# A change to a kernel

A Trainium2 kernel in raw Bass. Each change is traced through the code before it is run; then its result is given, and at the end why.

## The inputs

From the reference program:

~~~python
D_MODEL = 1024
BATCH = 1
SEQ = 256
DEPTH = 1
DEC_BATCH = 8
DEC_SEQ = 4
PAST_LEN = 2048
PAGE_SIZE = 128
D_PLE = 256
MIX_A = D_MODEL // 2
MIX_B = D_MODEL - MIX_A
H_A = 4
DV_A = MIX_A // H_A
DK_A = DV_A // 2
H_B = 4
DV_B = MIX_B // H_B
DK_B = DV_B
N_EXPERTS = 32
TOP_K = 4
D_FF = D_MODEL
SWIGLU_LIMIT = 7.0
SWIGLU_ALPHA = 1.702
CHUNK = 64
EXPERT_BLOCK = 128
LN_EPS = 1e-5
NORM_EPS = 1e-6
LB_FLOOR = 1e-20
DEEPNORM_ALPHA = (2 * DEPTH) ** 0.25
DEEPNORM_BETA = (8 * DEPTH) ** -0.25
SPLIT_SIZES = (H_A * DK_A, H_A * DK_A, MIX_A, MIX_A, H_A, H_A, H_B * DK_B, H_B * DK_B, MIX_B, MIX_B)
N_IN = sum(SPLIT_SIZES)
SPLIT_POINTS = tuple(int(s) for s in np.cumsum(SPLIT_SIZES)[:-1])
kernel_name = 'mlstm_hgrn2_moe_deepnorm_step'
~~~

The reference program's inputs, by name, type and shape:

~~~text
x_prompt: float32 [1, 256, 1024]
x_sample: float32 [8, 4, 1024]
state_mlstm_C: float32 [1, 8, 4, 64, 128]
state_mlstm_n: float32 [1, 8, 4, 64]
state_mlstm_m: float32 [1, 8, 4]
state_hgrn_S: float32 [1, 8, 4, 128, 128]
p_prompt: float32 [1, 1, 256, 256]
p_sample: float32 [1, 8, 4, 256]
ln_in_g: float32 [1024]
ln_in_b: float32 [1024]
w_in: float32 [1, 1024, 3592]
mlstm_ig_bias: float32 [1, 4]
mlstm_fg_bias: float32 [1, 4]
mlstm_norm_g: float32 [1, 512]
hgrn_lb_logits: float32 [1, 512]
hgrn_norm_g: float32 [1, 512]
w_out: float32 [1, 1024, 1024]
ln1_g: float32 [1, 1024]
ln1_b: float32 [1, 1024]
w_router: float32 [1, 1024, 32]
b_router: float32 [1, 32]
w_gate: float32 [1, 32, 1024, 1024]
b_gate: float32 [1, 32, 1024]
w_up: float32 [1, 32, 1024, 1024]
b_up: float32 [1, 32, 1024]
w_down: float32 [1, 32, 1024, 1024]
b_down: float32 [1, 32, 1024]
w_ple_gate: float32 [1, 1024, 1024]
w_ple_proj: float32 [1, 256, 1024]
ln2_g: float32 [1, 1024]
ln2_b: float32 [1, 1024]
~~~

## The kernel

This version passes the check below. Parts that the changes do not touch are left out, as marked.

~~~python
from contextlib import ExitStack
import numpy as np
import concourse.bass as bass
from concourse import mybir
F32 = mybir.dt.float32
BF16 = mybir.dt.bfloat16
I32 = mybir.dt.int32
U32 = mybir.dt.uint32
U8 = mybir.dt.uint8
ALU = mybir.AluOpType
ACT = mybir.ActivationFunctionType
AX_X = mybir.AxisListType.X
P = 128
D = 1024
KT = D // P
NP, NSEQ, TS = 256, 8, 4
NS = NSEQ * TS
QW = D // 4
NT = NP + NS
TILES = [(0, P), (P, P), (NP, NS)]
H = 4
DKA, DV = 64, 128
NE, TOPK = 32, 4
DPLE = 256
BLK = 64
NPAIR = NE // 2
NXP = (NT * TOPK - 1) // BLK // 2 + 1
NEXTRA = 2 * NXP
NBLK = NE + NEXTRA
CHUNKS = [BLK * c for c in range(1, -(-NT // BLK))]
ALPHA = 2.0 ** 0.25
LN_EPS, NORM_EPS, LB_FLOOR = 1e-5, 1e-6, 1e-20
PLE_PAIR0, PLE_LAST = 5, 14
BIAS_PAIR = 3
UNITS = [(0, (0,)), (0, (1,)), (1, (0,)), (1, (1,)), (2, (0, 1))]
ROUTE_BANKS = (7, 2, 0)
ROW_BANKS, KEY_BANKS = (7, 2), (5, 6)
V_BANKS = ((6, 7, 5), (2, 3, 2))
RANK_BANK, STAT_BANK = 4, 3
FIRST_BANKS = (6, 4, 2)
LAST_UNITS, LAST_BANKS = (0, 2, 1, 3, 4), (6, 7, 4, 5, 0)
CB_BANKS = (6, 7, 6, 7, 6)
GATHERS = NPAIR - 2
LIMIT, SWIGLU_ALPHA = 7.0, 1.702
LEVELS = [1, 2, 4, 8, 16, 32, 64]
RING = 12
W_GROUPS = [2056, 1544, 0, 512, 2568, 1024, 3080]
IF_TILE, VW = 8, 129
V_B = 4 * VW
IF_COL = 1536
IN_SLOTS = 4 * len(W_GROUPS)
# ... lines 52 to 58 stand in the diff
STAGES = [(p, w) for p in range(NPAIR - 2) for w in range(3)] + \
         [(LAST - 1, 0), (LAST - 1, 1), (LAST, 0), (LAST, 1), (LAST - 1, 2), (LAST, 2)]
CF_IDENT, CF_SAME, CF_QUARTER, CF_FIRST = 0, 128, 256, 260
CF_ONES, CF_TRI, CF_HEAD, CF_PMOD, CF_IOTA, CF_SEQ, CF_TRI4 = 260, 388, 516, 1028, 1156, 1220, 1228
CF_SEQH = 1356
CF_W = 1388
C_UNITS = [(0, 0), (0, 1), (1, 0), (1, 1)]
S_UNITS = [(0, 0), (1, 0), (2, 0), (3, 0), (0, 1), (1, 1), (2, 1), (3, 1)]
STATE_BANKS = (6, 7, 2)
def constant_arrays():
    p = np.arange(P)[:, None]
    t = np.arange(P)[None, :]
    f = np.zeros((P, CF_W), np.float32)
    f[:, CF_IDENT:CF_IDENT + P] = p == t
    f[:, CF_ONES:CF_ONES + P] = 1.0
    f[:, CF_TRI:CF_TRI + P] = t >= p
    for h in range(H):
        f[h, CF_HEAD + h * P:CF_HEAD + (h + 1) * P] = 1.0
    f[:, CF_PMOD:CF_PMOD + BLK] = p % NE
    f[:, CF_IOTA:CF_IOTA + BLK] = np.arange(BLK)
    f[:, CF_SEQ:CF_SEQ + NSEQ] = (p % NS // TS) == np.arange(NSEQ)
    for h in range(H):
        f[h * NS:(h + 1) * NS, CF_SEQH + h * NSEQ:CF_SEQH + (h + 1) * NSEQ] = f[h * NS:(h + 1) * NS, CF_SEQ:CF_SEQ + NSEQ]
    f[:, CF_SAME:CF_SAME + P] = p % NS == t % NS
    f[:, CF_TRI4:CF_TRI4 + P] = t % NS >= p
    f[:, CF_QUARTER:CF_QUARTER + 4] = p // NS == np.arange(4)
    m = np.zeros((P, 2 + len(LEVELS), P), np.float32)
    m[:, 0] = p == t
    for n, half in enumerate(LEVELS):
        m[:, 1 + n] = (p // (2 * half) == t // (2 * half)) & (p % (2 * half) < half) & (t % (2 * half) >= half)
    s, u = p % NS, t[:, 0:NS]
    for n in range(3):
        m[:, 1 + len(LEVELS), n * NS:(n + 1) * NS] = m[s[:, 0], n, 0:NS]
    m[:, 1 + len(LEVELS), 3 * NS:4 * NS] = (u >= s) & (s // TS == u // TS)
    return f, m.reshape(P, -1)
class Steps:
    def __init__(self, eng, sem):
        self.eng, self.sem, self.n = eng, sem, 0
    def __call__(self, ins):
        self.n += 1
        ins.then_inc(self.sem, 1)
        self.eng.wait_ge(self.sem, self.n)
def trunk_step(nc, a, o):
    w_in = a["w_in"][0].rearrange("(kt p) n -> p kt n", p=P)
    w_out = a["w_out"][0].rearrange("(kt p) n -> kt p n", p=P)
# ... lines 104 to 109 stand in the diff
    p_src = [a["p_prompt"][0, 0, 0:P, :], a["p_prompt"][0, 0, P:NP, :],
             a["p_sample"].rearrange("l b t d -> (l b t) d")]
    y_dst = [o[0][0, 0:P, :], o[0][0, P:NP, :], o[1].rearrange("b t d -> (b t) d")]
    with ExitStack() as ctx:
        place = {}
        free = [-(-nc.sbuf_base // 32) * 32]
        def sb(name, shape, dt=F32):
            size = {F32: 4, I32: 4, U32: 4, BF16: 2, U8: 1}[dt]
            for n in shape[1:]:
                size *= n
            place[name] = (free[0], free[0] + size)
            free[0] += -(-size // 32) * 32
            return nc.alloc_sbuf_tensor_at(name, shape, dt, offset=place[name][0])
        def over(name, shape, first, skip, until, dt=F32):
            at, size = place[first][0] + skip, {F32: 4, BF16: 2}[dt]
            for n in shape[1:]:
                size *= n
            assert at + size <= place[until][1], (name, at + size - place[until][1])
            return nc.alloc_sbuf_tensor_at(name, shape, dt, offset=at)
        class Semaphores(dict):
            def __missing__(self, name):
                self[name] = ctx.enter_context(nc.semaphore(name))
                return self[name]
        S = Semaphores()
        slot_full = [S[f"slot_full{n}"] for n in range(RING)]
        more_full = [S[f"more_full{n}"] for n in range(2)]
        ring = sb("ring", [P, RING, D])
        xs, xq = sb("xs", [P, 2, D]), sb("xq", [P, QW])
        lnq, ln_q = sb("lnq", [P, 4, 6]), sb("ln_q", [P, 2, QW])
        ln_g, ln_b = sb("ln_g", [P, D]), sb("ln_b", [P, D])
        xT = sb("xT", [P, KT, NT])
        cf = sb("cf", [P, CF_W])
        masks = sb("masks", [P, (2 + len(LEVELS)) * P], U8)
        eps = sb("eps", [P, 4])
        lns = sb("lns", [P, 3, 2, 6])
        gb_rows, gb, shift = sb("gb_rows", [2 * KT, P]), sb("gb", [P, 2 * KT]), sb("shift", [P, 4])
        mv = sb("mv", [P, 3, 4])
        w_if = sb("w_if", [P, KT, 2 * H])
        w_r = sb("w_r", [P, KT, NE])
        br = sb("br", [P, NE])
        G = sb("G", [P, H, NT])
        KB, QB = sb("KB", [P, H, NT]), sb("QB", [P, H, NT])
        GB, OA = sb("GB", [P, H, NT]), sb("OA", [P, H, NT])
        QK = sb("QK", [P, 4, NT])
        T = [sb("T0", [P, H, NT])]
        EM = sb("EM", [P, H, NT])
        T += [sb(f"T{n}", [P, H, NT]) for n in (1, 2, 3)]
        V = sb("V", [P, 2, V_B + H * DV])
        Vs = sb("Vs", [P, 2, VW])
        AB, ABs = sb("AB", [P, H, 3, P]), sb("ABs", [P, NS])
        AA, AAs = sb("AA", [P, H, 3, P]), sb("AAs", [P, NS])
        S0 = sb("S0", [P, NSEQ, H, DV])
        C0 = sb("C0", [P, NSEQ, 2, DV])
        n0 = sb("n0", [P, 2, NSEQ])
        rows = sb("rows", [H, 6, NT])
        r_bias = sb("r_bias", [H, 2])
        m0 = sb("m0", [H, 1 + NSEQ])
        r_start = sb("r_start", [H, 1 + NSEQ])
        cols = sb("cols", [P, 2, 3, H])
        colsq = sb("colsq", [P, 3])
        kd_s = sb("kd_s", [P, H, NS])
        KBq, KAq = sb("KBq", [P, DV]), sb("KAq", [P, DKA])
        sums, fac = sb("sums", [P, 18]), sb("fac", [P, 18])
        den, den2 = sb("den", [P, 9]), sb("den2", [P, 9])
        inter = sb("inter", [P, 2, NS + NSEQ])
        decB = sb("decB", [P, H, NSEQ])
        qg = sb("qg", [P, H, NS])
        qn = sb("qn", [P, H, NS])
        r_int = sb("r_int", [H, NS + NSEQ])
        gains = sb("gains", [P, 2, H])
        lb = sb("lb", [P, 6, H])
        logit = sb("logit", [P, NE])
        top_v = sb("top_v", [P, 3, 8])
        top_i = sb("top_i", [P, 3, 8], U32)
        top_f = sb("top_f", [P, 3, 8])
        neg_v = sb("neg_v", [P, 3])
        gsum = sb("gsum", [P, 3])
        gate = sb("gate", [P, 3, TOPK])
        oneh = sb("oneh", [P, 3, TOPK, NE])
        pick = sb("pick", [P, 3, NE])
        ex = sb("ex", [P, 4, NE])
        row_of = sb("row_of", [P, 3, NE + 1])
        gate_of = sb("gate_of", [P, 3, NE + 1])
        blk_e = sb("blk_e", [P, NBLK])
        blk_ei, blk_ci = sb("blk_ei", [P, NBLK], I32), sb("blk_ci", [P, NBLK], I32)
        pT = sb("pT", [P, DPLE // P, NT])
        n_exti = sb("n_exti", [P, 1], I32)
        bias3, gates_T = sb("bias3", [3 * NE, 2, D], BF16), sb("gates_T", [NE, NT])
        sel = [sb(f"sel{n}", [3 * NE, 2, BLK], BF16) for n in range(2)]
        xb_s = sb("xb_s", [3 * NS, D], BF16)
        n_old = nc.alloc_sbuf_tensor_at("n_old", [P, H * DKA], F32, offset=place["xb_s"][0])[3 * NS:3 * NS + NSEQ, :]
        ident_b, ident_s = sb("ident_b", [P, P], BF16), sb("ident_s", [3 * NS, NS], BF16)
        w_rq = over("w_rq", [P, KT, NE], "masks", 0, "masks")
        ext = over("ext", [P, NEXTRA, NE], "rows", 4 * 4 * NT, "rows")
        sel2 = nc.alloc_sbuf_tensor_at("sel2", [NE, D], BF16, offset=place["T2"][0])
        def view(buf, start, size):
            flat = buf[:, :, :].rearrange("p a b -> p (a b)") if len(buf.shape) == 3 \
                else buf[:, :, :, :].rearrange("p a b c -> p (a b c)")
            return flat[:, start:start + size]
        reset = OA
        va_T = view(AA, 0, H * NT).rearrange("p (h t) -> p h t", h=H)
        ib_T = EM
        qi_w, qg_w = T[3], QB
        UA, UB = view(EM, 0, 9 * DV), view(T[1], 0, 9 * DV)
        HA, HB = T[2], T[3]
        VBA, VBB = over("VBA", [P, NSEQ * DV], "rows", 0, "rows")[:, :], view(QB, 0, NSEQ * DV)
        KBt = view(AB, 0, 2 * 512).rearrange("p (i n) -> p i n", i=2)
        KAt = view(AA, 0, 2 * 256).rearrange("p (i n) -> p i n", i=2)
        sp_s, cp_s, np_s = view(T[3], 0, 512), view(T[3], 512, 256), view(T[3], 768, H * DKA)[0:1, :]
        p_in = view(V, 0, 3 * DPLE).rearrange("p (i d) -> p i d", i=3)
        more = [nc.alloc_sbuf_tensor_at(f"more{n}", [P, 2, D], F32, offset=place[b][0]) for n, b in enumerate(("ln_g", "xT"))]
        once = [nc.alloc_sbuf_tensor_at(f"once{n}", [P, 2, D], F32, offset=place[b][0] + skip)
                for n, (b, skip) in enumerate((("T1", 0), ("V", 0), ("S0", 0), ("S0", 8 * D), ("C0", 0)))]
        assert place["T2"][1] - place["T1"][0] >= 8 * D and place["V"][1] - place["V"][0] >= 8 * D
        assert place["ln_b"][1] - place["ln_g"][0] >= 8 * D and place["xT"][1] - place["xT"][0] >= 8 * D
        ln2_g, ln2_b = over("ln2_g", [P, D], "S0", 0, "S0"), over("ln2_b", [P, D], "S0", 4 * D, "S0")
        x1, x1q = over("x1", [P, 2, D], "G", 20480, "EM"), over("x1q", [P, QW], "G", 28672, "EM")
        rest_q = over("rest_q", [P, QW], "G", 29696, "EM")
        rests = over("rests", [P, 2, D], "G", 12288, "EM")
        xb = over("xb", [P, 2, 3, D], "G", 0, "EM", BF16)
        xbq = over("xbq", [P, 3, QW], "G", 32768, "EM", BF16)
        xTe = [over("xTe0", [P, KT, 4 * BLK], "G", 12288, "EM"), over("xTe1", [P, KT, 4 * BLK], "V", 0, "V")]
        xT4 = over("xT4", [P, KT, 4, NS], "T3", 0, "T3")
        g_s = over("g_s", [P, D], "G", 20480, "EM")
        h_s = over("h_s", [P, D], "G", 24576, "EM")
        hTe = over("hTe", [P, KT, 2 * BLK], "G", 28672, "EM")
        hTe_last = over("hTe_last", [P, KT, 2 * BLK], "G", 12288, "EM")
        y_s = over("y_s", [P, D], "G", 32768, "EM")
        GT = [over(f"GT{n}", [P, NT], "AB", 1152 * n, "AB") for n in range(3)]
        OH = over("OH", [P, 3, 4 * BLK], "AA", 3072, "AA", BF16)
        GW = over("GW", [P, 3, 2 * BLK], "AA", 0, "AA")
        xT2 = over("xT2", [P, KT, NT], "T1", 0, "T2")
        ple = over("ple", [P, 3, D], "S0", 8 * D, "C0")
        ple_w = [over("ple_w0", [P, D], "C0", 4 * D, "C0"), over("ple_w1", [P, D], "T3", 0, "T3")]
        ps = ctx.enter_context(nc.psum_tensor("ps", [P, 8, 512], F32))
        def place_of(t):
            return FIRST[t] if t < len(FIRST) else (t - len(FIRST)) % NWIDE
        def wide(t):
            n = place_of(t)
# ... lines 249 to 255 stand in the diff
                return 16
            earlier = len(range(2 * n, PRE, RING)) if n < 6 else 0
            return 16 * (earlier + 1 + ((t - NONCE) // NWIDE if t >= len(FIRST) else 0))
        def by_row(t):
            return t.rearrange("r (k p) -> r p k", k=KT)
        def by_step(t):
            return t.rearrange("r (p k) -> r k p", k=KT)
        def tokens(i):
            return xs[:, i, :] if i < 2 else xq[:, :]
        def normed(i):
            return x1[:, i, :] if i < 2 else x1q[:, :]
        ident = cf[:, CF_IDENT:CF_IDENT + P]
        ones = cf[:, CF_ONES:CF_ONES + P]
        tri = cf[:, CF_TRI:CF_TRI + P]
        iota = cf[:, CF_IOTA:CF_IOTA + NE]
        seq_of = cf[:, CF_SEQ:CF_SEQ + NSEQ]
        def head_row(h, n=P):
            return cf[0:H, CF_HEAD + h * P:CF_HEAD + h * P + n]
        def mask(n):
            return masks[:, n * P:(n + 1) * P]
        def mask_q(n):
            return masks[:, (1 + len(LEVELS)) * P + n * NS:(1 + len(LEVELS)) * P + (n + 1) * NS]
        def quarter(h):
            return slice(NS * h, NS * h + NS)
        def state_of(n):
            if n < len(C_UNITS):
                g, q = C_UNITS[n]
                return C0[:, 4 * q:4 * q + 4, g, :]
            h, q = S_UNITS[n - len(C_UNITS)]
            return S0[:, 4 * q:4 * q + 4, h, :]
        def scores(buf, part=P):
            return buf[0:part, :, 0:3:2, :]
        def flat(buf):
            return buf[:, :, :].rearrange("p h t -> p (h t)")
        def value(i, n):
            c, w = (n * VW, VW) if n < H else (V_B + (n - H) * DV, DV)
            return V[:, i, c:c + w]
        def state_bank(n):
            return STATE_BANKS[n % 3]
        def windows(buf):
            return buf.rearrange("p h (b m) -> p h b m", b=NSEQ)[:, :, :, 0:TS]
        num_a = ps[:, 4:8, 0:2 * VW].rearrange("p b (q v) -> p b q v", v=VW)
        num_b = ps[:, 3:6, :].rearrange("p b n -> p (b n)")[:, 0:9 * DV]
        def columns(i, half, bank):
            if i < 2:
                return [(ps[:, bank, :], slice(half * 512, (half + 1) * 512))]
            return [(ps[NS * q:NS * q + NS, bank, 0:256], slice(q * 256, (q + 1) * 256)) for q in (2 * half, 2 * half + 1)]
        def out_bank(i, half):
            return 2 * i + half if i < 2 else 4
        def first_xT(i, q):
            t0, r = TILES[i]
            for c in range(4):
                k = 4 * q + c if i < 2 else 2 * c + q
                yield k, xT[:, k, t0:t0 + r], ps[:, FIRST_BANKS[i] + q, c * r:c * r + r]
        NLV = 2 + len(LEVELS)
        LVL_TILE = {10: 0, 11: 1, 13: 2, 14: 3, 15: 4, 16: 5, 17: 6, 18: 7, 19: 8}
        NPROJ = 29
        rows_iota = cf[:, CF_IOTA:CF_IOTA + BLK]
        block = ctx.enter_context(nc.Block())
        @block.sync
        def _(sp):
            used = [0]
            for i in range(2):
                sp.dma_start(xs[:, i, :], x_src[i]).then_inc(S[f"x_in{i}"], 16)
            for q, x in enumerate(quarters(x_src[2])):
                sp.dma_start(xq[q * NS:(q + 1) * NS, :], x).then_inc(S["x_in2"], 16)
            sp.dma_start(cf[:, 0:CF_FIRST], a["const_f"][:, 0:CF_FIRST]).then_inc(S["ident_in"], 16)
            for n, v in enumerate(("ln_in_g", "ln_in_b")):
                sp.dma_start(gb_rows[n * KT:(n + 1) * KT, :], a[v].rearrange("(k p) -> k p", k=KT)).then_inc(S["ident_in"], 16)
            def wide_free(t, j=None):
                if t < len(FIRST):
                    n = FIRST[t]
                    if n == 6:
                        return sp.wait_ge(S["x_norm"], 6)
                    if n == 7:
                        return sp.wait_ge(S["router_mm"], 3)
                    if n == 8:
                        return sp.wait_ge(S["out_mm"], 6)
                    if n == 9:
                        return sp.wait_ge(S["st_mm"], 2)
                    if n == 10 or n == 11:
                        return sp.wait_ge(S[f"s_out{n - 10}"], 16)
                    if n == 12:
                        return sp.wait_ge(S["c_out"], 16 * H)
                    return sp.wait_ge(S["slots_used"], range(2 * n + 1, PRE, RING)[-1] + 1)
                before = t - NWIDE if t >= len(FIRST) + NWIDE else FIRST.index(place_of(t))
                stage, n = divmod(before, KT)
                if n >= KT - 2:
                    p, w = STAGES[stage] if stage < len(STAGES) else (NPAIR, stage - len(STAGES))
                    sem, count, per = S[("gate_mm", "up_mm", "y_mm")[w]], 4 * (p + 1), 4
                else:
                    sem, count, per = S["slots_used"], PRE + stage * (KT - 2) + n + 1, USED_PER
                sp.wait_ge(sem, count if j is None else j * per + count)
            def ring_load(src, split):
                n, s = used[0], used[0] % RING
                if n >= RING:
                    sp.wait_ge(S["slots_used"], n - RING + 1)
                dst = ring[:, s, :].rearrange("p (k n) -> p k n", k=2) if split else ring[:, s, :]
                sp.dma_start(dst, src).then_inc(slot_full[s], 16)
                used[0] += 1
            for n, c0 in enumerate(W_GROUPS):
                if n == 1:
                    sp.dma_start(cf[:, CF_FIRST:], a["const_f"][:, CF_FIRST:]).then_inc(S["const_in"], 16)
                    for v, dst in (("ln_in_g", ln_g), ("ln_in_b", ln_b)):
                        sp.dma_start(dst[:, :], a[v].partition_broadcast(P)).then_inc(S["ln1_in"], 16)
                for q in range(4):
                    ring_load(w_in[:, 2 * q:2 * q + 2, c0:c0 + 512], True)
            for k in range(KT):
                ring_load(w_out[k], False)
# ... lines 365 to 370 stand in the diff
                for t, (w, k, q) in enumerate((w, k, q) for w in range(3) for k in range(KT // 2) for q in range(2)):
                    t += NPAIR * PER
                    wide_free(t, j)
                    sp.dma_start(wide(t).rearrange("p k n -> p (k n)"),
                                 w_ex[w][bass.ds(e[q], 1), k, :, :].rearrange("e p n -> p (e n)")
                                 ).then_inc(wide_sem(t), 16)
            sp.wait_ge(S["pos_ok"], 1)
            extra = sp.value_load(n_exti[0:1, 0:1], min_val=0, max_val=NXP)
            with sp.If(extra > 0):
                with sp.Fori(0, NXP) as j:
                    with sp.If(extra > j):
                        e = [sp.value_load(blk_ei[0:1, bass.ds(j * 2 + (NE + q), 1)], min_val=0, max_val=NE - 1)
                             for q in range(2)]
                        extra_weights(j, e)
            for i, (_, r) in enumerate(TILES):
                sp.wait_ge(S["x_norm"], 7 + i)
                if i < 2:
                    sp.dma_start(y_dst[i], xs[:, i, :]).then_inc(S["y_out"], 16)
                else:
                    for q, y in enumerate(quarters(y_dst[2])):
                        sp.dma_start(y, xq[q * NS:(q + 1) * NS, :]).then_inc(S["y_out"], 16)
            sp.wait_ge(S["y_out"], 16 * 6)
        @block.gpsimd
        def _(pool):
            pool.wait_ge(S["ident_in"], 48)
            with nc.allow_non_contiguous_dma(reason="small vectors laid out by partition"):
                pool.dma_start(lb[:, 0, :], a["hgrn_lb_logits"][0].rearrange("(h d) -> d h", d=P)).then_inc(S["vec_in"], 16)
                pool.dma_start(gains[:, 0, :], a["mlstm_norm_g"][0].rearrange("(h d) -> d h", d=P)).then_inc(S["vec_in"], 16)
                pool.dma_start(gains[:, 1, :], a["hgrn_norm_g"][0].rearrange("(h d) -> d h", d=P)).then_inc(S["vec_in"], 16)
                pool.dma_start(r_bias[:, 0:1], a["mlstm_ig_bias"].rearrange("l h -> h l")).then_inc(S["vec_in"], 16)
                pool.dma_start(r_bias[:, 1:2], a["mlstm_fg_bias"].rearrange("l h -> h l")).then_inc(S["vec_in"], 16)
                pool.dma_start(m0[:, 1:1 + NSEQ], a["state_mlstm_m"][0].rearrange("b h -> h b")).then_inc(S["vec_in"], 16)
                pool.dma_start(w_if[:, :, :], w_in[:, :, IF_COL:IF_COL + 2 * H]).then_inc(S["vec_in"], 16)
                pool.wait_ge(S["ln_var"], 1)
                for n, name in enumerate(("b_gate", "b_up")):
                    pool.dma_start(view(T[n], 0, D)[0:NE, :], a[name][0]).then_inc(S["early_in"], 16)
                pool.dma_start(flat(T[3]), a["const_m"]).then_inc(S["early_in"], 16)
                for i, (_, r) in enumerate(TILES):
                    pool.dma_start(p_in[0:r, i, :], p_src[i]).then_inc(S["early_in"], 16)
                pool.wait_ge(S["slots_used"], 8)
                pool.dma_start(n_old, a["state_mlstm_n"][0].rearrange("b h d -> b (h d)")).then_inc(S["state_in"], 16)
                for h in range(H):
                    g, hh = h // 2, h % 2
                    pool.dma_start(C0[64 * hh:64 * hh + 64, :, g, :],
                                   a["state_mlstm_C"][0, :, h].rearrange("b d v -> d b v")).then_inc(S["state_in"], 16)
                pool.dma_start(S0[:, :, :, :].rearrange("p b h v -> p (b h) v"),
                               a["state_hgrn_S"][0].rearrange("b h d v -> d (b h) v")).then_inc(S["state_in"], 16)
                pool.dma_start(w_r[:, :, :], a["w_router"][0].rearrange("(p kt) n -> p kt n", p=P)).then_inc(S["router_in"], 16)
                pool.dma_start(br[:, :], a["b_router"][0].partition_broadcast(P)).then_inc(S["router_in"], 16)
                pool.wait_ge(S["setup"], 2)
                pool.dma_start(ln_g[:, :], a["ln1_g"][0].partition_broadcast(P)).then_inc(S["ln2_in"], 16)
                pool.dma_start(ln_b[:, :], a["ln1_b"][0].partition_broadcast(P)).then_inc(S["ln2_in"], 16)
            pool.wait_ge(S["rows_ok"], 1)
            with nc.allow_non_contiguous_dma(reason="small states laid out by partition"):
                pool.dma_start(o[4][0].rearrange("b h -> h b"), rows[:, 3, NP - 1:NP]).then_inc(S["m_out"], 16)
                pool.dma_start(o[8][0].rearrange("b h -> h b"), rows[:, 3, NP + TS - 1:NT:TS]).then_inc(S["m_out"], 16)
            pool.wait_ge(S["lvl_mm"], 8)
            nc.gpsimd.memset(qi_w[:, :, :], 0.0).then_inc(S["qi_zero"], 1)
            pool.wait_ge(S["mix_ok"], NLV)
            pool.wait_ge(S["qg_ok"], 1)
            nc.gpsimd.memset(qg_w[:, :, :], 0.0).then_inc(S["qi_zero"], 1)
            pool.wait_ge(S["qi_zero"], 2)
            nc.gpsimd.tensor_copy(windows(qg_w), qg[:, :, :].rearrange("p h (b t) -> p h b t", b=NSEQ)).then_inc(S["qgw_ok"], 1)
            def spread_values(dst, src):
                return nc.gpsimd.tensor_tensor(dst.rearrange("p (b v) -> p b v", b=NSEQ),
                                               src.unsqueeze(1).to_broadcast([P, NSEQ, DV]),
                                               seq_of.unsqueeze(2).to_broadcast([P, NSEQ, DV]), ALU.mult)
            pool.wait_ge(S["v_ok"], 3)
            pool.wait_ge(S["rbc_mm"], H)
            pool.wait_ge(S["m_out"], 32)
            spread_values(VBA, Vs[:, 0, 0:DV]).then_inc(S["vb_ok"], 1)
            pool.wait_ge(S["vec_in"], 16 * 7)
            for j in range(H):
                if j == 2:
                    pool.wait_ge(S["inter_ok"], 1)
                    pool.wait_ge(S["qn_ok"], 1)
                    pool.wait_ge(S["numA_mm"], 2)
                    nc.gpsimd.tensor_tensor(C0[:, :, :, :], C0[:, :, :, :],
                                            inter[:, :, NS:NS + NSEQ].rearrange("p g b -> p b g").unsqueeze(3).to_broadcast([P, NSEQ, 2, DV]),
                                            ALU.mult).then_inc(S["old_ok"], 1)
# ... lines 451 to 457 left out
            for q in range(2):
                mine = S0[:, 4 * q:4 * q + 4, :, :]
# ... lines 460 to 462 left out
            with nc.allow_non_contiguous_dma(reason="small states laid out by partition"):
                pool.wait_ge(S["state_added"], len(C_UNITS))
                for h in range(H):
                    g, lo = h // 2, 64 * (h % 2)
                    pool.dma_start(o[6][0, :, h].rearrange("b d v -> d b v"), C0[lo:lo + 64, :, g, :]).then_inc(S["c_out"], 16)
                for q in range(2):
                    pool.wait_ge(S["state_added"], len(C_UNITS) + 4 * q + 4)
                    pool.dma_start(o[9][0, 4 * q:4 * q + 4].rearrange("b h d v -> d (b h) v"),
                                   S0[:, 4 * q:4 * q + 4, :, :].rearrange("p b h v -> p (b h) v")).then_inc(S[f"s_out{q}"], 16)
# ... lines 472 to 488 left out
            for q in range(2):
                pool.wait_ge(S[f"s_out{q}"], 16)
# ... lines 491 to 501 left out
        def _(pe):
            mm = nc.tensor.matmul
            def slot_ready(n):
                pe.wait_ge(slot_full[n % RING], 16 * (n // RING + 1))
# ... lines 506 to 552 left out
            def transpose_p():
                pe.wait_ge(S["early_in"], 16 * 6)
                for i, (t0, r) in enumerate(TILES):
# ... lines 556 to 576 left out
            def transpose_v(src, base, banks):
                for i, (t0, r) in enumerate(TILES):
# ... lines 579 to 586 left out
            def gate_columns():
# ... lines 588 to 594 left out
                for i, (t0, r) in enumerate(TILES[0:2]):
                    for q, row in enumerate((0, 2, 1)):
# ... lines 597 to 599 left out
                for q, row in enumerate((0, 2, 1)):
# ... lines 601 to 633 left out
            def sample_a():
# ... lines 635 to 640 left out
                for b in range(NSEQ):
                    for h in range(H):
                        last = mm(ps[NS * h:NS * h + NS, 2, 0:DV], qi_w[:, h, NS * b:NS * b + NS], C0[:, b, h // 2, :],
# ... lines 644 to 681 left out
            def sample_b():
# ... lines 683 to 686 left out
                for b in range(NSEQ):
                    for h in range(H):
                        last = mm(ps[NS * h:NS * h + NS, 5, 0:DV], qg_w[:, h, NS * b:NS * b + NS], S0[:, b, h, :],
# ... lines 690 to 701 left out
            for c, (g, j) in enumerate(tiles):
# ... lines 703 to 741 left out
            def transpose_keys_a():
                pe.wait_ge(S["mixB"], 3)
                for i, (t0, r) in enumerate(TILES[0:2]):
# ... lines 745 to 747 left out
            def transpose_keys_b():
# ... lines 749 to 751 left out
                for i, (t0, r) in enumerate(TILES[0:2]):
# ... lines 753 to 889 left out
            def all_gates():
                pe.wait_ge(S["cb_added"], 5 * BIAS_PAIR)
                for i, (t0, r) in enumerate(TILES):
# ... lines 893 to 923 left out
            def gates_to_rows(bank):
                for i, (t0, r) in enumerate(TILES):
# ... lines 926 to 939 left out
            def products(p, bank0, lhs, w, sel_p, after_k, done, halves_last=False):
# ... lines 941 to 943 left out
                def one_half(k, half, tiles):
                    for q, t in enumerate(tiles):
# ... lines 946 to 952 left out
                for k in range(KT):
                    first = STAGES.index((p, w)) * KT if isinstance(p, int) else NPAIR * PER + w * KT
                    tiles = [first + 2 * (k // 2) + q for q in range(2)]
                    if k % 2 == 0:
                        for t in tiles:
                            if isinstance(p, int):
                                pe.wait_ge(wide_sem(t), wide_full(t))
                            else:
                                pe.wait_ge(wide_sem(t), (p - NPAIR) * (16 * PER // NWIDE) + wide_full(t))
                    for half in range(2):
                        if halves_last and k == KT - 2 and half == 1:
                            continue
# ... lines 965 to 1041 left out
            for p in range(NPAIR):
# ... lines 1043 to 1053 left out
                if p >= LAST - 1:
                    continue
# ... lines 1056 to 1114 left out
        def _(act):
            step = Steps(act, S["act_steps"])
            def f(out, in_, func, **kw):
                return nc.scalar.activation(out, in_, func, **kw)
# ... lines 1119 to 1121 left out
            def copy_quarters(g, b):
                for n, v in enumerate((g, b)):
# ... lines 1124 to 1153 left out
            def copy_values(base, banks, off, width):
                for i, (_, r) in enumerate(TILES):
                    act.wait_ge(S["vt_mm"], base + i + 1)
                    if i < 2:
                        last = f(V[:, i, off:off + H * width].rearrange("p (h v) -> p h v", v=width)[:, :, 0:DV],
# ... lines 1159 to 1170 left out
            for c, (buf, j) in enumerate(dest):
# ... lines 1172 to 1321 left out
            for p in range(NPAIR):
# ... lines 1323 to 1325 left out
                if 1 <= p < LAST:
                    copy_y(p - 1)
                    if p == PLE_LAST:
                        for i, (_, r) in enumerate(TILES):
                            act.wait_ge(S["ple_added"], 5 * KT)
                            w = D if i < 2 else QW
# ... lines 1332 to 1375 left out
        def _(dve):
# ... lines 1377 to 1464 left out
            for n in range(2):
                b, part = view(T[n], 0, D)[0:NE, :], view(T[3], 0, D)[0:NE, :]
# ... lines 1467 to 1501 left out
            step(nc.vector.memset(V[:, :, DV:V_B:VW], 1.0))
# ... lines 1503 to 1677 left out
            def mixed(u_mm, banks, gate_t, dst, done):
                for i, (t0, r) in enumerate(TILES):
# ... lines 1680 to 1809 left out
            def ple_take(n):
                for u, (i, halves) in enumerate(UNITS):
# ... lines 1812 to 1821 left out
            def add_biases():
                for n, (i, halves) in enumerate(UNITS):
# ... lines 1824 to 1826 left out
            def add_embeds():
                dve.wait_ge(S["ple_added"], 5 * (KT + 1))
                for i, (_, r) in enumerate(TILES):
                    step(tt(tokens(i), tokens(i), ple[:, i, 0:D if i < 2 else QW], ALU.add))
# ... lines 1831 to 1833 left out
            for i, (_, r) in enumerate(TILES):
# ... lines 1835 to 1840 left out
            for i, (_, r) in enumerate(TILES):
# ... lines 1842 to 1862 left out
            for i, (_, r) in enumerate(TILES):
# ... lines 1864 to 1906 left out
            nc.vector.tensor_copy(y_s[:, 512:D], ps[:, 3, :]).then_inc(S["y_half"], 1)
            for m, (n, bank) in enumerate(zip(LAST_UNITS, LAST_BANKS)):
# ... lines 1909 to 1952 left out
_INS = ["x_prompt", "x_sample", "state_mlstm_C", "state_mlstm_n", "state_mlstm_m", "state_hgrn_S", "p_prompt",
        "p_sample", "ln_in_g", "ln_in_b", "w_in", "mlstm_ig_bias", "mlstm_fg_bias", "mlstm_norm_g",
        "hgrn_lb_logits", "hgrn_norm_g", "w_out", "ln1_g", "ln1_b", "w_router", "b_router", "w_gate", "b_gate",
# ... lines 1956 to 1958 left out
def kernel(**inputs):
# ... lines 1960 to 1970 left out
    outs = [nc.dram_tensor(f"out_{n}", shape, _mybir.dt.float32, kind="ExternalOutput").ap()
            for n, shape in enumerate(_OUTS)]
# ... lines 1973 to 1975 left out
~~~

## The check

Each version is built for the chip and then run in the instruction-level simulator with its race detector on. The run must end, and the outputs must be finite and agree with the reference within bounds. A version can fail by a data race, a semaphore race, a deadlock, NaN or inf, wrong values, a read of memory that it has not written, or a refusal by the build. The simulator fills memory that was never written with NaN and refuses most reads of bytes that still belong to an earlier tile.

## Change 1, to the kernel above

~~~diff
--- before.py
+++ after.py
@@ -52,7 +52,8 @@
 OUT_SLOT0 = IN_SLOTS
 PRE = OUT_SLOT0 + KT
 NWIDE, NONCE = 8, 5
-FIRST = [0, 1, 12, 10, 11, 2, 3, 4, 5, 8, 6, 9, 7]
+FIRST = [0, 1, 12, 2, 10, 3, 11, 4, 5, 8, 6, 9, 7]
+JOINED = {4: 6}
 PER = 3 * KT
 USED_PER = PER - 6
 LAST = NPAIR - 1
@@ -104,6 +105,7 @@
     w_pg = a["w_ple_gate"][0].rearrange("(p kt) n -> kt p n", p=P)
     w_pp = a["w_ple_proj"][0].rearrange("(kt p) n -> kt p n", p=P)
     w_ex = [a[n].rearrange("l e (p kw k2) n -> (l e) kw p (k2 n)", p=P, k2=2) for n in ("w_gate", "w_up", "w_down")]
+    w_four = a["w_gate"].rearrange("l e (p kw k4) n -> (l e) kw p (k4 n)", p=P, k4=4)
     x_src = [a["x_prompt"][0, 0:P, :], a["x_prompt"][0, P:NP, :], a["x_sample"].rearrange("b t d -> (b t) d")]
     def quarters(rows):
         return [rows[:, q * QW:(q + 1) * QW] for q in range(4)]
@@ -249,7 +251,7 @@
             return ring[:, 2 * n:2 * n + 2, :] if n < 6 else more[n - 6] if n < NWIDE else once[n - NWIDE]
         def wide_sem(t):
             n = place_of(t)
-            return slot_full[2 * n] if n < 6 else more_full[n - 6] if n < NWIDE else S[f"once_full{n - NWIDE}"]
+            return slot_full[2 * n] if n < 6 else more_full[n - 6] if n < NWIDE else S[f"once_full{min(n, 10) - NWIDE}" if n < 12 else "once_full4"]
         def wide_full(t):
             n = place_of(t)
             if n >= NWIDE:
@@ -365,6 +367,13 @@
             for stage, (p, w) in enumerate(STAGES):
                 for t, (k, q) in enumerate((k, q) for k in range(KT // 2) for q in range(2)):
                     t += stage * KT
+                    if t in JOINED.values():
+                        continue
+                    if t in JOINED:
+                        for n in range(2):
+                            sp.wait_ge(S[f"s_out{n}"], 16)
+                        sp.dma_start(S0[:, :, :, :].rearrange("p b h v -> p (b h v)"), w_four[2 * p + q, k // 2]).then_inc(wide_sem(t), 16)
+                        continue
                     wide_free(t)
                     sp.dma_start(wide(t).rearrange("p k n -> p (k n)"), w_ex[w][2 * p + q, k]).then_inc(wide_sem(t), 16)
             def extra_weights(j, e):
~~~

### Trace

1. The hunks in order.
 - `FIRST` is reordered: the places of tiles 3 to 6 go from 10, 11, 2, 3 to 2, 10, 3, 11. A new `JOINED = {4: 6}` is added.
 - `w_four` is a new view of `w_gate` in DRAM with four rows per partition.
 - `wide_sem` maps places 10 and 11 to `once_full2`; place 12 keeps `once_full4`.
 - The sync load loop skips t=6. At t=4 it waits on `s_out0` and `s_out1` and issues one DMA into all of `S0`.

2. Places and bytes. `once` is built from `("T1", 0), ("V", 0), ("S0", 0), ("S0", 8 * D), ("C0", 0)`, so place 10 is S0 bytes 0 to 8191 and place 11 is S0 bytes 8192 to 16383. `S0` is [128, 8, 4, 128] in fp32, which is 4096 elements or 16384 bytes per partition. The flattened destination is [128, 4096] and covers exactly places 10 and 11, in that order. It does not reach `C0`.

3. Does the source put the right rows there? In stage 0, `(p, w)` is (0, 0), and t counts k outside q, so t=4 is k=2, q=0 and t=6 is k=3, q=0. Both tiles belong to expert 0.
 - The old sources are `w_ex[0][0, 2]` and `w_ex[0][0, 3]`. On partition p they hold rows 8p+4, 8p+5 and rows 8p+6, 8p+7.
 - The new source is `w_four[0, 1]`, with rows 8p+4·1+0..3, so 8p+4 to 8p+7, each 1024 wide.
 - The first 2048 elements land in place 10, which PE reads for t=4, and the next 2048 in place 11, which it reads for t=6.

 The values match. Weight index 0 is `w_gate`, and `w == 0` holds for stage 0, so the hard-coded tensor is right.

4. Is the DMA legal? The source is [128, 4096] with 16 KiB contiguous per partition; the destination is SBUF with the partition in dim 0 and a contiguous run. It is plain fp32 on the SP queue, with no cast. The Trainium skill's DMA page takes the engine count from the slowest dim, 128, giving 16 engines, and the descriptor count is far below 65,535 per engine. Its mention of awkward rows concerns rows above 64 KiB. The operands close as legal.

5. Semaphores. `wide_sem(4)`: n=10, min(10, 10)-8 = 2, so `once_full2`. `wide_sem(6)`: n=11, min(11, 10)-8 = 2, the same. Place 8 gives `once_full0`, place 9 gives `once_full1`, place 12 gives `once_full4`. `wide_full` returns 16 for n >= `NWIDE`. A single DMA adds 16 to `once_full2`, so PE's waits for t=4 and t=6 both mean that the whole transfer has landed. No second DMA adds to it, so no mixture of increments can meet the wait. `once_full3` loses its producer; the printed consumers go through `wide_sem`, which no longer names it.

6. Ordering of the S0 overwrite. The stores are `S0[:, 4 * q:4 * q + 4, :, :]` for q=0, 1, each with `.then_inc(S[f"s_out{q}"], 16)`. Before the change each half waited on its own semaphore: `sp.wait_ge(S[f"s_out{n - 10}"], 16)`. The joined DMA waits on both, at 16, a full DMA count. The stores themselves wait on `state_added` up to 8 and 12. So the joined write has the union of the guards the two separate writes had.

7. Do tiles 3 and 5 still take free ring slots? Place 2 is ring slots 4 and 5. With `PRE` = 36, `range(5, 36, 12)` ends at 29, so the wait is `slots_used` >= 30. Place 3 is slots 6 and 7, last index 31, so the wait is 32. Both guards depend on the place and not on t. `wide_full` for place 2 counts slots 4, 16, 28, so 3 earlier loads and 16·4 = 64; the same formula holds for place 3. This closes.

8. Reuse of places after the first round. For t >= 13 the place is (t-13) % 8, so 10, 11 and 12 never recur in the weight ring. For t=15, place 2, `before` is `FIRST.index(2)` = 3, which gives stage 0, n=3 and `slots_used` >= 40; the tile now in place 2 is t=3, the fourth consumed. For t=16, place 3, index 5 gives 42, for t=5. For t=17, place 4, the index is still 7, so the wait goes to `gate_mm` >= 4. The increments themselves sit in left-out lines, but `t - NWIDE` already uses n from 0 to 5 in the same formula, so a count per tile in consumption order is what the code requires. The reordered indices follow the tiles correctly.

9. Can sync block in a cycle? Sync order is now t=2 (`c_out` 64), t=3 (`slots_used` 30), t=4 (`s_out0`, `s_out1`), t=5 (32). Before it was `c_out`, `s_out0`, `s_out1`, 30, 32. All 36 ring loads are issued before this loop, so `slots_used` 30 to 32 needs no weight tile. `s_out1` was already required before t=4 was issued, and still is. Tile 3 loses its wait on `s_out0` and now waits for `slots_used` 30. Tile 6's data is issued earlier than before, and its skipped `wide_free` is covered by step 6. No new edge leads from a later sync load to an earlier wait.

10. Other tenants of the bytes. `ln2_g` and `ln2_b` lie over S0 bytes 0 to 8191, and `ple` over S0 byte 8192 onward. Place 10 is now read by t=4 instead of t=3, and place 11 by t=6 instead of t=4, so the read of each half moves to a later k. Is a later writer ordered behind t=6? A wait on `slots_used` 41 would have covered the old t=4 and would not cover t=6, whose free signal is `gate_mm`. The loads of `ln2_g` and the first writes of `ple` are in left-out lines. The printed constant `PLE_PAIR0 = 5` suggests that the embedding work starts at pair 5, several pairs after stage 0, but this alone does not fix the wait. The point stays open, with no printed line showing a fault.

11. Extra blocks. `extra_weights` adds `NPAIR * PER` = 384 to t, so neither `JOINED` nor places 8 to 12 are met, and its cyclic places are unchanged. The test `t in JOINED` is made only in the main loop, after `t += stage * KT`, so later stages cannot match 4 or 6.

12. Weighing. Source rows, destination bytes, semaphore count, the guard on the old states and the sync order all hold. The riskiest new access is the single write over the whole of `S0`, closed by the loop `sp.wait_ge(S[f"s_out{n}"], 16)` over both n. What remains is the reuse of S0's bytes by `ln2_*` and `ple` in unseen lines, a possible race only if a wait there counted the old tile. The forecast is a pass.

Verdict before the run: it passes the check (chance of passing: 82 in 100).

### Result

The version read memory that it had not written, or went out of bounds.

~~~text
RuntimeError: Attempt to read data for sbuf tensor once2_141 (id: 98) accessed memory that's potentially conflicting with
  - S0_85 (line 124, 
~~~

## Trying a fix

The message says that a read through the tensor `once2` met bytes that conflict with `S0`; "line 124" belongs to the entry for `S0`, and the text is cut there. In the change, the joined DMA writes `S0[:, :, :, :]`, while PE takes tiles 4 and 6 through `wide(t)`, which returns `once[10 - NWIDE]` and `once[11 - NWIDE]`. The addresses agree, but the last write under `once2` or `once3` is gone, so the bytes still belong to `S0` when they are read. The destination of the new `sp.dma_start` set this off. A repair that keeps the joined DMA must write and read these 16384 bytes under one tensor. Naming `once[2]` as destination cannot do it, as it holds only 8192 bytes. Place 11 has the same slip, so both places become halves of one `[P, 4, D]` tensor.

~~~diff
--- before.py
+++ after.py
@@ -222,5 +222,7 @@
         more = [nc.alloc_sbuf_tensor_at(f"more{n}", [P, 2, D], F32, offset=place[b][0]) for n, b in enumerate(("ln_g", "xT"))]
         once = [nc.alloc_sbuf_tensor_at(f"once{n}", [P, 2, D], F32, offset=place[b][0] + skip)
-                for n, (b, skip) in enumerate((("T1", 0), ("V", 0), ("S0", 0), ("S0", 8 * D), ("C0", 0)))]
+                for n, (b, skip) in enumerate((("T1", 0), ("V", 0), ("C0", 0)))]
+        four = over("four", [P, 4, D], "S0", 0, "S0")
+        once[2:2] = [four[:, 0:2, :], four[:, 2:4, :]]
         assert place["T2"][1] - place["T1"][0] >= 8 * D and place["V"][1] - place["V"][0] >= 8 * D
         assert place["ln_b"][1] - place["ln_g"][0] >= 8 * D and place["xT"][1] - place["xT"][0] >= 8 * D
@@ -373,5 +375,5 @@
                         for n in range(2):
                             sp.wait_ge(S[f"s_out{n}"], 16)
-                        sp.dma_start(S0[:, :, :, :].rearrange("p b h v -> p (b h v)"), w_four[2 * p + q, k // 2]).then_inc(wide_sem(t), 16)
+                        sp.dma_start(four[:, :, :].rearrange("p k n -> p (k n)"), w_four[2 * p + q, k // 2]).then_inc(wide_sem(t), 16)
                         continue
                     wide_free(t)
~~~

The DMA and both PE reads now use `four`, so the read meets bytes of its own tensor. Its 16384 bytes fill `S0` exactly, within the assertion of `over`. The list keeps five entries in the old order, and slices are already what `wide` returns for the ring. Semaphores and counts stay as they were. The remaining risk is a left-out wait before `ln2_g` or `ple` that counts the old consumption order; a pass remains the likelier result. Chance of passing: 80 in 100.

The patched version passed the check.

The run confirms that the refusal is gone with `four` as the tensor of both the write and the reads; the patched version was not run on a chip. The patch keeps the joined DMA and adds no wait. Addresses, data and order are those of the failing version, so it only satisfies the check's rule on tensors. The run also met no fault from the left-out waits that the forecast guessed at, though those lines are not printed and cannot be traced here.

## Why change 1 failed

The rule comes from the message and from the check's statement that most reads of bytes still belonging to an earlier tile are refused: for most reads, bytes must be read under the tensor that wrote them. Before the change, the load and PE both went through `wide(t)`, which kept this. In the failing version the code already shows the right data at the right addresses before the read, so on this fault only the checker objects. No chip run is shown.

The trace in hindsight. The miss begins in step 2, whose statements about addresses are true. It noted that the destination "covers exactly places 10 and 11" and did not ask under which tensor the bytes are written and read. The printed code showed it: `wide` returns `once[n - NWIDE]`, and `once` is allocated separately over `S0`. Step 5 counted PE's waits rightly, but a wait does not change ownership.

The false step is step 12. It named this very write as the riskiest access but closed it with the `s_out` waits, which order the write after the stores and leave ownership as it is, and it said that only the reuse by `ln2_*` and `ple` remained.

Step 10's open question about that reuse is not what the message reports. The patched version keeps the consumption order and those overlays, and passes.

Steps 3, 5, 7 and 9, on the source rows, the semaphore counts, ring places 2 and 3 and the sync order, hold.

To carry over. When a DMA is redirected to a tensor that merely shares addresses with the one its consumer reads, check that writer and reader use the same allocated tensor: this simulator tracks which tensor owns the bytes, and correct addresses and waits do not satisfy it.
